# A change to a kernel

A Trainium2 kernel in raw Bass. Each change is traced through the code before it is run; then its result is given, and at the end why.

## The inputs

From the reference program:

~~~python
D_MODEL = 1024
BATCH = 1
SEQ = 128
DEPTH = 1
DEC_BATCH = 1
DEC_SEQ = 1024
PAST_LEN = 128
GRID_W = 64
GLA_HEADS = 4
GLA_KEY = D_MODEL // 2
GLA_VAL = D_MODEL
GLA_DK = GLA_KEY // GLA_HEADS
GLA_DV = GLA_VAL // GLA_HEADS
GATE_RANK = 16
GLA_TAU = 16.0
GLA_CHUNK = 64
S5_WIDTH = D_MODEL
S5_GROUP = 16
S5_GROUPS = S5_WIDTH // S5_GROUP
S5_STATE = 64
S5_CHUNK = 128
LRU_WIDTH = 3 * D_MODEL // 2
LRU_BLOCK = 128
LRU_BLOCKS = LRU_WIDTH // LRU_BLOCK
LRU_CONV = 4
LRU_C = 8.0
MLP_HIDDEN = 4 * D_MODEL
ALPHA = (2.0 * DEPTH) ** 0.25
BETA = (8.0 * DEPTH) ** -0.25
IN_WIDTHS = (GLA_KEY, GLA_KEY, GLA_VAL, GLA_VAL, 2 * GATE_RANK, S5_WIDTH, LRU_WIDTH, LRU_WIDTH, 3 * D_MODEL)
IN_COLS = sum(IN_WIDTHS)
kernel_name = "hybrid_gla_s5_rglru_flow_step"
F32 = jnp.float32
~~~

The reference program's inputs, by name, type and shape:

~~~text
x_prompt: float32 [1, 128, 1024]
x_sample: float32 [1, 1024, 1024]
state_gla: float32 [1, 1, 2, 4, 128, 256]
state_s5_re: float32 [1, 1, 2, 64, 64]
state_s5_im: float32 [1, 1, 2, 64, 64]
state_lru: float32 [1, 1, 2, 1536]
c: float32 [1, 1024]
c_ctx: float32 [1024]
w_ada: float32 [1, 1024, 6144]
b_ada: float32 [1, 6144]
w_in: float32 [1, 1024, 10272]
gla_w_gate: float32 [1, 2, 16, 512]
gla_b_gate: float32 [1, 2, 512]
gla_norm_g: float32 [1, 1024]
s5_lam_re: float32 [1, 2, 64, 64]
s5_lam_im: float32 [1, 2, 64, 64]
s5_log_step: float32 [1, 2, 64]
s5_b_re: float32 [1, 64, 64, 16]
s5_b_im: float32 [1, 64, 64, 16]
s5_c_re: float32 [1, 64, 16, 64]
s5_c_im: float32 [1, 64, 16, 64]
s5_d: float32 [1, 1024]
s5_w_glu: float32 [1, 1024, 1024]
lru_conv_w: float32 [1, 4, 1536]
lru_conv_b: float32 [1, 1536]
lru_w_a: float32 [1, 2, 12, 128, 128]
lru_b_a: float32 [1, 2, 1536]
lru_w_i: float32 [1, 2, 12, 128, 128]
lru_b_i: float32 [1, 2, 1536]
lru_lam: float32 [1, 2, 1536]
w_br_gla: float32 [1, 1024, 1024]
w_br_s5: float32 [1, 1024, 1024]
w_br_lru: float32 [1, 1536, 1024]
w_out: float32 [1, 1024, 1024]
ln1_g: float32 [1, 1024]
ln1_b: float32 [1, 1024]
ln2_g: float32 [1, 1024]
ln2_b: float32 [1, 1024]
w_mlp_in: float32 [1, 1024, 4096]
w_mlp_out: float32 [1, 4096, 1024]
~~~

## The kernel

This version passes the check below. Parts that the changes do not touch are left out, as marked.

~~~python
from contextlib import ExitStack
import numpy as np
import concourse.bass as bass
from concourse import mybir
F32 = mybir.dt.float32
F32R = mybir.dt.float32r
I32 = mybir.dt.int32
ALU = mybir.AluOpType
ACT = mybir.ActivationFunctionType
P = 128
D = 1024
KD = D // P
TC = 128
TS = 1024
T = TC + TS
NB = 3
BW = T // NB
GRID_W = 64
ROWS = TS // GRID_W
ALPHA = 2.0 ** 0.25
# ... lines 21 to 23 left out
DV = 256
RANK = 16
GLA_TAU = 16.0
GCH = 64
NPAIR = T // P
LBLK = 12
CONV = 4
LRU_C = 8.0
NMOD1 = 2 * KD
NROW = KD - 1
LXW = T + 6
LXC = 2
LXS = TC + 5
# ... lines 37 to 48 left out
UW = 1024
# ... lines 50 to 53 left out
    def __init__(self, eng, sem, i=0, per=0):
        self.eng, self.sem, self.base, self.per, self.n = eng, sem, i * per, per, 0
    def mark(self, ins):
        ins.then_inc(self.sem, 1)
        self.n += 1
# ... lines 59 to 73 left out
class Core:
    def __init__(self, nc, ctx, dram):
        self.nc, self.ctx, self.dram = nc, ctx, dram
        self.zero = ctx.enter_context(nc.sbuf_tensor("zero", [P, 1], F32))[:, 0:1]
        self.psum = ctx.enter_context(nc.psum_tensor("bank", [P, 8 * 512], F32))
        self.bank = [self.psum[:, i * 512:(i + 1) * 512] for i in range(8)]
        self.stage, self.sems = 1, []
    def sem(self, name):
        self.sems.append(self.nc.alloc_semaphore(name=f"stage{self.stage}_{name}"))
        return self.sems[-1]
# ... lines 84 to 88 left out
    def __init__(self, core, ctx, name, raw_width=UW):
        nc = core.nc
        self.core = core
# ... lines 92 to 105 left out
    def load(self, sync, u, par, src, width=UW):
# ... lines 107 to 146 left out
def modulate_and_lru(core, hhi, hlo, mod):
    nc, dram = core.nc, core.dram
    with ExitStack() as ctx:
        ctx.callback(core.end_stage)
        def sb(name, shape, dt=F32):
            return ctx.enter_context(nc.sbuf_tensor(name, shape, dt))
        def sem(name):
            return core.sem(name)
        NSR, NSC = 4, 5
        S = Stream(core, ctx, "lru")
        lw_raw = sb("lw_raw", [P, 4 * P])
# ... lines 158 to 165 stand in the diff
        s2 = sb("lru_s2", [P, LBLK, 2])
        acc = sb("lru_acc", [P, LBLK, 2])
        tiny = sb("lru_tiny", [P, 1])
        warm = sb("lru_warm", [P, 1])
        with ExitStack() as early:
            def tmp_sb(name, shape):
                return early.enter_context(nc.sbuf_tensor(name, shape, F32))
            x = tmp_sb("x", [P, KD, T])
            pos_r = tmp_sb("pos_r", [P, KD // 2, ROWS])
            pos_c = tmp_sb("pos_c", [P, KD // 2, GRID_W])
            crow = tmp_sb("crow", [P, 2, D])
            prod = tmp_sb("prod", [P, D])
            dot = tmp_sb("dot", [P, NROW, 2])
            wrow = [tmp_sb(f"wrow{s}", [P, D]) for s in range(NSR)]
# ... lines 180 to 188 left out
        at = [sb(f"at{d}", [P, T]) for d in range(2)]
        ht = [sb(f"ht{d}", [P, T]) for d in range(2)]
# ... lines 191 to 203 stand in the diff
        wrow_in = [sem(f"wrow_in{s}") for s in range(NSR)]
        wcol_in = [sem(f"wcol_in{s}") for s in range(NSC)]
# ... lines 206 to 213 stand in the diff
                sync.sem_inc(S.split_done, 2)
                def load_x(i):
# ... lines 216 to 220 left out
                def load_gates(i):
                    if i < LBLK:
# ... lines 223 to 233 stand in the diff
                    sync.dma_start(wrow[m % NSR][:], dram["w_ada_rows"][m]).then_inc(wrow_in[m % NSR], 16)
                def load_col(m):
                    if m >= NSC:
                        sync.wait_ge(col_used, m - NSC + 1)
                    sync.dma_start(wcol[m % NSC][:], dram["w_ada"][m]).then_inc(wcol_in[m % NSC], 16)
                def load_pixels(k):
                    sync.dma_start(x[:, k, :], dram["x_t"][k]).then_inc(x_in[k], 16)
                def store_y(i):
                    sync.wait_ge(y_done, i + 1)
                    sync.dma_start(dram["y_lru"][i + 1], y[:]).then_inc(y_out, 16)
                sync.dma_start(csilu[:], dram["cvec"]).then_inc(cvec_in, 16)
                load_col(0)
                sync.dma_start(crow[:].rearrange("p c d -> p (c d)"),
                               dram["crow"].rearrange("c d -> (c d)").partition_broadcast(P)).then_inc(crow_in, 16)
                for m in range(3):
                    load_row(m)
# ... lines 250 to 256 stand in the diff
                    load_pixels(k)
                load_row(4)
                load_col(5)
                load_row(5)
                load_col(6)
                load_pixels(3)
                load_row(6)
# ... lines 264 to 267 left out
                    load_pixels(k)
                load_col(8)
# ... lines 270 to 288 stand in the diff
                sync.wait_ge(y_out, 16 * LBLK)
            @block.gpsimd
            def _(pool):
# ... lines 292 to 300 left out
                for i in range(LBLK):
# ... lines 302 to 304 left out
                        S.split_lo(pool, 2 * i + 4, 0)
                    if i + 1 < LBLK:
# ... lines 307 to 320 stand in the diff
                        w = slice(k * P, (k + 1) * P)
# ... lines 322 to 331 stand in the diff
                    if i == 0:
                        pe.wait_ge(lo_done, KD * (b + 1))
                    if n >= 2:
                        pe.wait_ge(x_free, n - 1)
                    band(2 * i, b, core.bank[n % 2][:, 0:BW]).then_inc(x_mm, 1)
                def y_band(i, b):
                    if i:
# ... lines 339 to 345 stand in the diff
                        pe.wait_ge(xl_done, i + 1)
                    for g in range(first, first + count):
# ... lines 348 to 350 left out
                        if n >= 3:
                            pe.wait_ge(g_free, n - 2)
# ... lines 353 to 355 left out
                        pe.matmul(out, lw_lo[:, w], xc_hi[:, cols], start=False, stop=True).then_inc(g_mm, 1)
# ... lines 357 to 375 left out
            def _(act):
# ... lines 377 to 387 left out
                def evac_x(i, b):
# ... lines 389 to 395 left out
                    else:
                        c0 = LXS + b * BW - TC
# ... lines 398 to 444 left out
                for n in range(NB * KD):
                    b, k = divmod(n, KD)
                    act.wait_ge(h_done, n + 1)
                    act.activation(hhi[:, k, b * BW:(b + 1) * BW], h[n % 4][:], ACT.Copy).then_inc(hi_done, 1)
# ... lines 449 to 462 left out
                for i in range(LBLK):
# ... lines 464 to 476 left out
                    roots(i)
# ... lines 478 to 489 stand in the diff
                def coefficients():
                    dve.wait_ge(z_done, 2)
                    lam = params[:, :, PC_C:PC_C + 2]
                    st(dve.tensor_scalar(s1[:], z[:], 2.0, None, ALU.add))
# ... lines 494 to 506 left out
                    dve.sem_inc(c_done, 1)
                def convolve(i):
                    x = xc[i % 2]
                    dve.wait_ge(x_free, NB * (i + 1))
# ... lines 511 to 517 left out
                    ins.then_inc(conv_done, 1)
                    dve.wait_ge(conv_done, i + 1)
                def low_part(i):
                    dve.wait_ge(xh_done, i + 1)
# ... lines 522 to 553 left out
                def modulation():
                    dve.wait_ge(silu_done, 2)
                    for m in range(NROW):
                        dve.wait_ge(wrow_in[m % NSR], 16 * (m // NSR + 1))
                        for c in range(2):
                            ins = dve.scalar_tensor_tensor(prod[:], wrow[m % NSR][:], 1.0, crow[:, c, :], ALU.mult, ALU.mult,
                                                           accum_out=dot[:, m, c:c + 1])
                            ins.then_inc(row_used, 1)
                            dve.wait_ge(row_used, 2 * m + c + 1)
                    dve.wait_ge(small_in, 48)
                    for k in range(KD):
                        dve.wait_ge(x_in[k], 16)
                        xs = x[:, k, TC:].rearrange("p (r c) -> p r c", c=GRID_W)
                        dve.tensor_tensor(xs, xs, grid_table(pos_r, pos_c, k), ALU.add).then_inc(pos_done, 1)
                    bias = bada[:, 0:NMOD1].unsqueeze(2).to_broadcast([P, NMOD1, 2])
                    dve.wait_ge(col_used, NCOL)
                    st.mark(dve.tensor_tensor(mod[:, 0:NROW, :], dot[:], bias[:, 0:NROW], ALU.add))
                    st(dve.tensor_tensor(mod[:, NROW:NMOD1, :], core.bank[7][:, 0:2 * NCOL].rearrange("p (m c) -> p m c", c=2),
                                         bias[:, NROW:NMOD1], ALU.add))
                    st(dve.tensor_scalar(mod[:, KD:2 * KD, :], mod[:, KD:2 * KD, :], 1.0, None, ALU.add))
                    dve.wait_ge(pos_done, KD)
                    for n in range(NB * KD + 1):
                        if n < NB * KD:
                            b, k = divmod(n, KD)
                            if n >= 4:
                                dve.wait_ge(lo_done, n - 3)
                            lo, hi = b * BW, (b + 1) * BW
                            parts = [(0, lo, TC), (1, TC, hi)] if b == 0 else [(1, lo, hi)]
                            for c, x0, x1 in parts:
                                ins = dve.tensor_scalar(h[n % 4][:, x0 - lo:x1 - lo], x[:, k, x0:x1], mod[:, KD + k, c:c + 1],
                                                        mod[:, k, c:c + 1], ALU.mult, ALU.add)
                            ins.then_inc(h_done, 1)
                        if n:
                            b, k = divmod(n - 1, KD)
                            cols = slice(b * BW, (b + 1) * BW)
                            dve.wait_ge(hi_done, n)
                            dve.tensor_tensor(hlo[:, k, cols], h[(n - 1) % 4][:], hhi[:, k, cols].bitcast(F32),
                                              ALU.subtract).then_inc(lo_done, 1)
# ... lines 592 to 594 left out
                dve.sem_inc(zero_done, 1)
# ... lines 596 to 599 left out
                for i in range(LBLK):
# ... lines 601 to 604 left out
                    squares(i)
                    if i + 1 < LBLK:
# ... lines 607 to 618 stand in the diff
        ctx.callback(core.end_stage)
        def sb(name, shape, dt=F32):
            return ctx.enter_context(nc.sbuf_tensor(name, shape, dt))
        def sem(name):
            return core.sem(name)
        S = Stream(core, ctx, "gla")
# ... lines 625 to 641 left out
        ones = sb("ones", [P, P])
# ... lines 643 to 647 left out
        eps = sb("gla_eps", [P, 1])
# ... lines 649 to 656 left out
        y_out = [sem(f"y_out{b}") for b in range(NB)]
# ... lines 658 to 720 left out
        ITEM, FREED = {}, []
# ... lines 722 to 756 left out
        with nc.Block() as block:
# ... lines 758 to 822 left out
            def _(pe):
                def band(n):
                    u, b = divmod(n, NB)
                    if b == 0:
                        pe.wait_ge(S.split_done, u + 3)
                    if n >= 2:
                        pe.wait_ge(band_free, n - 1)
                    out = core.bank[n % 2][:, 0:BW]
                    cols = slice(b * BW, (b + 1) * BW)
                    for kk in range(KD):
                        w = slice(kk * P, (kk + 1) * P)
                        for x, (wts, r) in enumerate(((S.hi, hhi), (S.hi, hlo), (S.lo, hhi))):
                            mm = pe.matmul(out, wts[u % 2][:, w], r[:, kk, cols],
                                           start=(kk == 0 and x == 0), stop=(kk == KD - 1 and x == 2))
                    mm.then_inc(band_mm, 1)
                def item(key):
                    kind, h, d, x = key
                    n = ITEM[key]
                    if n >= 2:
                        on_dve, count = FREED[n - 2]
# ... lines 843 to 853 left out
                    elif kind == "value":
                        group = VALUES[h][x]
                        pe.wait_ge(band_free, NB * UNITS.index(("v", h, 1)) + group[-1] // NB + 1)
                        for y, n0 in enumerate(group):
                            for w in range(2):
                                c0 = y * DV + w * P
# ... lines 860 to 890 left out
                def outputs(h, s):
# ... lines 892 to 897 left out
                    for w in range(2):
# ... lines 899 to 901 left out
                        for c in inter:
                            half = c if d == 0 else 1 - c
                            t0 = n * P + half * GCH
# ... lines 905 to 1065 left out
            def _(dve):
# ... lines 1067 to 1095 left out
                def collect(h, s):
# ... lines 1097 to 1101 left out
                    psum = out_psum(s).rearrange("p (v t) -> p v t", v=2)
# ... lines 1103 to 1255 left out
def s5_and_gates(core, hhi, hlo):
    nc, dram = core.nc, core.dram
    with ExitStack() as ctx:
        ctx.callback(core.end_stage)
        def sb(name, shape, dt=F32):
            return ctx.enter_context(nc.sbuf_tensor(name, shape, dt))
        def sem(name):
            return core.sem(name)
# ... lines 1264 to 1270 left out
        S = Stream(core, ctx, "s5")
# ... lines 1272 to 1283 left out
        with ExitStack() as early:
            def tmp_sb(name, shape):
                return early.enter_context(nc.sbuf_tensor(name, shape, F32))
# ... lines 1287 to 1330 left out
        tab_in, y_out = [tab_in0, tab_in1], [y_out0, y_out1]
# ... lines 1332 to 1348 left out
        count = 2
# ... lines 1350 to 1359 left out
        with nc.Block() as block:
# ... lines 1361 to 1505 left out
            def _(pe):
                def band(n):
                    u, b = divmod(n, NB)
                    par = u % 2
                    if b == 0:
                        pe.wait_ge(S.split_done, u + 3)
                    if n >= 2:
                        pe.wait_ge(band_free, n - 1)
                    out = core.bank[n % 2][:, 0:BW]
                    cols = slice(b * BW, (b + 1) * BW)
                    for k in range(KD):
                        w = slice(k * P, (k + 1) * P)
                        for x, (wts, r) in enumerate(((S.hi, hhi), (S.hi, hlo), (S.lo, hhi))):
                            mm = pe.matmul(out, wts[par][:, w], r[:, k, cols],
                                           start=(k == 0 and x == 0), stop=(k == KD - 1 and x == 2))
                    mm.then_inc(band_done, 1)
# ... lines 1522 to 1732 left out
            def _(dve):
# ... lines 1734 to 1893 left out
                def states(n):
# ... lines 1895 to 1903 left out
                    dve.sem_inc(w_free, 1)
# ... lines 1905 to 1914 left out
                    dve.sem_inc(scan_done, 1)
# ... lines 1916 to 1925 left out
                    st.sync()
                    dve.sem_inc(rot_done, 1)
# ... lines 1928 to 1934 stand in the diff
        def sb(name, shape, dt=F32):
            return ctx.enter_context(nc.sbuf_tensor(name, shape, dt))
        def sem(name):
            return core.sem(name)
        USED0 = 9
        GLU, LRU, GLA_, S5_, OUT = range(5)
# ... lines 1941 to 1945 left out
        S = Stream(core, ctx, "mrg")
        yhi = sb("yhi", [P, LBLK, T], F32R)
# ... lines 1948 to 1956 stand in the diff
        yin_in = [sem(f"yin_in{s}") for s in range(4)]
        y_out = [sem(f"y_out{s}") for s in range(2)]
        gt_in = [sem(f"gt_in{s}") for s in range(2)]
        sq = yin_mem[:, 0:KD * BW].rearrange("p (k t) -> p k t", k=KD)
# ... lines 1961 to 1971 stand in the diff
                             "cent_done", "sq_done", "qs_done", "var_mm", "rs_done", "xh_done", "t_done", "h_hi", "lo_done",
                             "xa_done", "ahi_done", "alo_done", "out_done", "sum_s", "y_stored"))
        sd_s, ln_made = sem("sd_s"), sem("ln_made")
        x_in = [sem(f"x_in{m}") for m in range(KD)]
        WHI = [S.hi[0][:], S.hi[1][:]] + [yhi[:, n, 0:UW] for n in (8, 9, 10, 11, 0, 1)]
        WLO = [S.lo[0][:], S.lo[1][:]] + [ylo[:, n, 0:UW] for n in (8, 9, 10, 11, 0, 1)]
# ... lines 1978 to 2028 left out
        def band_cols(b):
            return slice(b * BW, (b + 1) * BW)
# ... lines 2031 to 2033 left out
        for ph, name, off in ((LRU, "y_lru", 1), (GLA_, "y_gla", 2), (S5_, "y_s5", 0)):
# ... lines 2035 to 2048 left out
        def fill_act(act, n, src=None, slot=None, f=None):
# ... lines 2050 to 2062 left out
            act.activation(dst, src, ACT.Copy).then_inc(hi_f, 1)
        def fill_dve(dve, n, src=None, slot=None, f=None):
# ... lines 2065 to 2072 left out
        with nc.Block() as block:
            @block.sync
            def _(sync):
                S.prime(sync)
                sync.sem_inc(used, USED0)
# ... lines 2078 to 2087 stand in the diff
                def lru_units(m):
# ... lines 2089 to 2109 stand in the diff
                    sync.wait_ge(filled, FILL[OUT] + m + 1)
                    sync.dma_start(x1[:, m, :], dram["x_t"][m]).then_inc(x_in[m], 16)
# ... lines 2112 to 2127 left out
                for b in range(NB):
                    for half in range(2):
                        ks = slice(half * KD // 2, (half + 1) * KD // 2)
                        sync.wait_ge(out_done, KD * b + KD // 2 * (half + 1))
                        sync.dma_start(dram["y"].rearrange("k p t -> p k t")[:, ks, band_cols(b)],
                                       x1[:, ks, band_cols(b)]).then_inc(y_stored, 16)
# ... lines 2134 to 2140 stand in the diff
                with pool.Fori(0, 4) as i:
                    for j in range(2):
# ... lines 2143 to 2148 left out
                for ph in (GLA_, S5_):
                    with pool.Fori(0, 4) as i:
# ... lines 2151 to 2156 stand in the diff
                                       ALU.subtract).then_inc(S.split_done, 1)
            @block.tensor
            def _(pe):
                def tile_product(ph, i, j):
                    order = ORDER[ph]
                    pe.wait_ge(S.bank_free[j], 12 * ph + 3 * i + 3)
                    for k, slot in enumerate(order):
# ... lines 2164 to 2169 left out
                        pe.wait_ge(filled, FILL[ph] + k + 1)
# ... lines 2171 to 2183 left out
                def ready(n):
# ... lines 2185 to 2190 left out
                    else:
                        eng, count = FREED[n - 6]
                        pe.wait_ge(act_free if eng == "act" else dve_free, count)
# ... lines 2194 to 2207 left out
                def visit(n):
                    kind, i, x, b, u = VISITS[n]
                    ready(n)
                    if kind == "out":
                        if x == 0:
                            pe.wait_ge(alo_done, EVAC[i, HG - 1, b])
                        products(n, range(HG), 0, HG - 1, HG * (x % 2), yhi[:, KD:], ylo[:, KD:])
                    else:
# ... lines 2216 to 2225 stand in the diff
                ready(1)
                products(1, range(KD - 1), 0, KD - 1, 0, yhi, ylo)
                products(0, [KD - 1], 0, KD - 1, 0, yhi, ylo)
                products(1, [KD - 1], 0, KD - 1, 0, yhi, ylo)
# ... lines 2230 to 2252 left out
            def _(act):
                def issue_s5(k):
# ... lines 2255 to 2266 stand in the diff
                for m in range(KD):
                    if m < 2:
                        act.wait_ge(filled, KD)
                    else:
                        act.wait_ge(y_out[m % 2], 16 * (m // 2))
# ... lines 2272 to 2278 left out
                    act.dma_start(dram["y_s5"][m], gt[m % 2][:]).then_inc(y_out[m % 2], 16)
# ... lines 2280 to 2283 left out
                def unit_hi(u):
# ... lines 2285 to 2291 left out
                    act.activation(WHI[SLOT[u]], S.raw[u % 2], ACT.Copy).then_inc(S.hi_done, 1)
# ... lines 2293 to 2327 left out
                def rstd(q):
                    act.wait_ge(var_mm, q + 1)
                    if q:
                        act.wait_ge(xh_done, KD * q)
                    act.activation(sd, core.bank[7][:, 0:BW], ACT.Ln, bias=eps[:, 0:1]).then_inc(sd_s, 1)
                    act.wait_ge(sd_s, q + 1)
                    act.activation(sd, sd, ACT.Exp, scale=-0.5).then_inc(rs_done, 1)
                def high(b, ks):
                    for k in ks:
                        act.wait_ge(xh_done, KD * b + k + 1)
# ... lines 2338 to 2341 left out
                    for k in ks:
                        act.wait_ge(t_done, KD * b + k + 1)
                        act.activation(yhi[:, k, band_cols(b)], sq[:, k, :], ACT.Copy).then_inc(h_hi, 1)
                def residual(b, k):
                    act.wait_ge(t_done, KD * b + k + 1)
                    xk = x1[:, k, band_cols(b)]
                    act.activation(xk, xk, ACT.Identity, scale=ga[:, k:k + 1], bias=ba[:, k:k + 1]).then_inc(xa_done, 1)
                def final(b, k):
                    act.wait_ge(xh_done, KD * (NB + b) + k + 1)
                    xk = x1[:, k, band_cols(b)]
                    act.activation(xk, xk, ACT.Identity, scale=lnp[:, 2, k:k + 1], bias=lnp[:, 3, k:k + 1]).then_inc(out_done, 1)
                for m in range(KD):
# ... lines 2354 to 2356 left out
                    act.wait_ge(merged_done, m + 1)
                    if m >= 4:
# ... lines 2359 to 2368 stand in the diff
                    if b == 2 and x == 0:
                        high(0, (6, 7))
# ... lines 2371 to 2410 left out
            def _(dve):
# ... lines 2412 to 2415 left out
                for m in range(KD):
                    dve.wait_ge(S.bank_free[m % 2], 3 * (m // 2) + 6)
                    gm = gt[m % 2][:]
                    tmp = x1[:, m % 2, :]
                    st(dve.tensor_tensor(tmp, yhi[:, m, :].bitcast(F32), ylo[:, m, :].bitcast(F32), ALU.add))
                    dve.tensor_tensor(gm, gm, tmp, ALU.mult).then_inc(glu_done, 1)
                    dve.wait_ge(glu_done, m + 1)
                    if m < 4:
# ... lines 2424 to 2436 stand in the diff
                    dve.wait_ge(used, USED0 + USED[ph] + k * (m + 1))
                    dve.wait_ge(gt_in[par], 16 * (4 * (ph - 1) + m // 2 + 1))
                    for b in range(NB):
                        cols = slice(b * BW, (b + 1) * BW)
                        bk, dst, g = core.bank[3 * par + b][:, 0:BW], x1[:, m, cols], gt[par][:, cols]
                        if ph == LRU:
                            ins = dve.tensor_tensor(dst, bk, g, ALU.mult)
                            ins.then_inc(S.bank_free[par], 1)
                        else:
                            st(dve.tensor_tensor(g, bk, g, ALU.mult))
                            dve.tensor_tensor(dst, dst, g, ALU.add).then_inc(S.bank_free[par], 1)
                    dve.wait_ge(S.bank_free[par], 3 * (4 * ph + m // 2) + 6)
# ... lines 2449 to 2459 stand in the diff
                    gated(GLA_, m)
# ... lines 2461 to 2466 stand in the diff
                    if m == KD - 2:
# ... lines 2468 to 2473 stand in the diff
                    m = VISITS[n][2]
                    dve.wait_ge(x_in[m], 16)
                    xs = x1[:, m, TC:].rearrange("p (r c) -> p r c", c=GRID_W)
                    dve.tensor_tensor(xs, xs, grid_table(pos_r, pos_c, m), ALU.add).then_inc(pos_added, 1)
                def add_sum(m, b, first):
                    xs = xsum[:, band_cols(b)]
# ... lines 2480 to 2483 left out
                def combine(n):
# ... lines 2485 to 2489 left out
                    dve.scalar_tensor_tensor(xk, xk, ALPHA, mt[n % 2], ALU.mult, ALU.add).then_inc(mixed, 1)
                    dve.wait_ge(mixed, n + 1)
                    add_sum(m, b, n % KD == 0)
                    if n % KD == KD - 1:
                        dve.sem_inc(xs_done, 1)
                def centre(q, b):
                    dve.wait_ge(mean_mm, q + 1)
# ... lines 2497 to 2500 left out
                def spread(q):
                    dve.wait_ge(sq_done, 2 * q + 2)
                    if q:
                        dve.wait_ge(var_mm, q)
                    for half in (4, 2):
                        st(dve.tensor_tensor(sq[:, 0:half], sq[:, 0:half], sq[:, half:2 * half], ALU.add))
                    dve.tensor_tensor(qs, sq[:, 0], sq[:, 1], ALU.add).then_inc(qs_done, 1)
                def scaled(q, b, k):
                    if k == 0:
                        dve.wait_ge(rs_done, q + 1)
                    xk = x1[:, k, band_cols(b)]
                    dve.tensor_tensor(xk, xk, sd, ALU.mult).then_inc(xh_done, 1)
                def low(b, k):
                    dve.wait_ge(h_hi, KD * b + k + 1)
                    dve.tensor_tensor(ylo[:, k, band_cols(b)], sq[:, k, :], yhi[:, k, band_cols(b)].bitcast(F32),
                                      ALU.subtract).then_inc(lo_done, 1)
                def evac_in(n):
# ... lines 2518 to 2525 stand in the diff
                    kind, i, m, b, u = VISITS[n]
# ... lines 2527 to 2529 left out
                    for c, c0, c1 in parts(b):
                        ins = dve.scalar_tensor_tensor(x1[:, m, c0:c1], core.bank[n % 6][:, c0 - b * BW:c1 - b * BW],
                                                       mod[:, 5 * KD + m, c:c + 1], x1[:, m, c0:c1], ALU.mult, ALU.add)
                    ins.then_inc(dve_free, 1)
                    if i == NHG - 1:
                        dve.wait_ge(dve_free, FREED[n][1])
                        add_sum(m, b, m == 0)
                        if m == KD - 1:
                            dve.sem_inc(xs_done, 1)
# ... lines 2539 to 2593 left out
def build(nc, dram):
    with ExitStack() as ctx:
        core = Core(nc, ctx, dram)
        mod = ctx.enter_context(nc.sbuf_tensor("mod", [P, 6 * KD, 2], F32))
        with ExitStack() as hctx:
            hhi = hctx.enter_context(nc.sbuf_tensor("hhi", [P, KD, T], F32R))
            hlo = hctx.enter_context(nc.sbuf_tensor("hlo", [P, KD, T], F32R))
            modulate_and_lru(core, hhi, hlo, mod)
# ... lines 2602 to 2609 stand in the diff
def tables():
    quarter = D // 4
# ... lines 2612 to 2621 left out
def layout(a):
# ... lines 2623 to 2625 left out
    part = [w_in[:, cols[n]:cols[n + 1]] for n in range(9)]
    q, k, v, r, glr, u, lx, ly, gates = part
# ... lines 2628 to 2635 stand in the diff
    ulx, uly, ug = units(lx, slice(None)), units(ly, slice(None)), units(gates, slice(None))
    out["lru_units"] = np.stack([ulx, uly], axis=1).reshape(2 * LBLK, P, UW)
    wa, wi = f["lru_w_a"][0], f["lru_w_i"][0]
    out["lru_w"] = np.ascontiguousarray(np.stack([wa[0], wi[0], wa[1], wi[1]], axis=1).transpose(0, 2, 1, 3)).reshape(LBLK, P, 4 * P)
    def rows(m):
        return m.reshape(-1, LBLK, P)
# ... lines 2642 to 2672 left out
    st = np.stack([f["state_s5_re"][0, 0], f["state_s5_im"][0, 0]])
# ... lines 2674 to 2698 left out
    arrays, dram = {}, {}
    for name, a in layout(inputs).items():
        arrays[f"in_{name}"] = a
        dram[name] = nc.dram_tensor(f"in_{name}", a.shape, mybir.dt.from_np(a.dtype), kind="ExternalInput").ap()
    for name, shape in SCRATCH.items():
        dram[name] = nc.dram_tensor(f"mid_{name}", shape, F32, kind="Internal").ap()
    for name, shape in OUTPUTS.items():
        dram[name] = nc.dram_tensor(f"out_{name}", shape, F32, kind="ExternalOutput").ap()
# ... lines 2707 to 2713 left out
~~~

## The check

Each version is built for the chip and then run in the instruction-level simulator with its race detector on. The run must end, and the outputs must be finite and agree with the reference within bounds. A version can fail by a data race, a semaphore race, a deadlock, NaN or inf, wrong values, a read of memory that it has not written, or a refusal by the build. The simulator fills memory that was never written with NaN and refuses most reads of bytes that still belong to an earlier tile.

## Change 1, to the kernel above

~~~diff
--- before.py
+++ after.py
@@ -158,8 +158,7 @@
         lw_hi = sb("lw_hi", [P, 4 * P], F32R)
         lw_lo = sb("lw_lo", [P, 4 * P], F32R)
         params = sb("lru_params", [P, LBLK, NPC])
-        ada = [sb(f"ada{s}", [P, UW]) for s in range(NB)]
-        bada = sb("bada", [P, 6 * KD])
+        bada = sb("bada", [P, NMOD1])
         csilu = sb("csilu", [P, KD, 2])
         z = sb("lru_z", [P, LBLK, 2])
         s1 = sb("lru_s1", [P, LBLK, 2])
@@ -191,13 +190,12 @@
         y = sb("lru_y", [P, T])
         fin = sb("lru_fin", [P, 2, LBLK])
         (params_in, lw_in, lw_hi_done, lw_done, zero_done, z_done, c_done, dve_s, act_s, x_mm, x_free, y_mm,
-         y_free, g_mm, g_free, ada_used, conv_done, xh_done, xl_done, tanh_done, s_done, f_done, b_done, dir_done, y_done,
-         y_out, fin_out, mod_done) = (
+         y_free, g_mm, g_free, conv_done, xh_done, xl_done, tanh_done, s_done, f_done, b_done, dir_done, y_done,
+         y_out, fin_out) = (
             sem(n) for n in (
                 "params_in", "lw_in", "lw_hi_done", "lw_done", "zero_done", "z_done", "c_done", "dve_s", "act_s",
-                "x_mm", "x_free", "y_mm", "y_free", "g_mm", "g_free", "ada_used", "conv_done", "xh_done", "xl_done",
-                "tanh_done", "s_done", "f_done", "b_done", "dir_done", "y_done", "y_out", "fin_out", "mod_done"))
-        ada_in = [sem(f"ada_in{s}") for s in range(NB)]
+                "x_mm", "x_free", "y_mm", "y_free", "g_mm", "g_free", "conv_done", "xh_done", "xl_done",
+                "tanh_done", "s_done", "f_done", "b_done", "dir_done", "y_done", "y_out", "fin_out"))
         cvec_in, small_in, crow_in, silu_done, row_used, col_used, pos_done, h_done, hi_done, lo_done = (
             sem(n) for n in ("cvec_in", "small_in", "crow_in", "silu_done", "row_used", "col_used", "pos_done", "h_done", "hi_done",
                              "lo_done"))
@@ -206,8 +204,6 @@
         x_in = [sem(f"x_in{k}") for k in range(KD)]
         GN = 4 * NB
         NCOL = NMOD1 - NROW
-        NLATE = 6 * KD - NMOD1
-        LATE_BANK = (3, 4, 7)
         with nc.Block() as block:
             @block.sync
             def _(sync):
@@ -223,11 +219,6 @@
                         if i:
                             sync.wait_ge(lw_done, i)
                         sync.dma_start(lw_raw[:], dram["lru_w"][i]).then_inc(lw_in, 16)
-                def load_ada(i):
-                    for a in range(NB * i, min(NB * i + NB, NLATE)):
-                        if i:
-                            sync.wait_ge(ada_used, a - NB + 1)
-                        sync.dma_start(ada[a % NB][:], dram["w_ada"][NCOL + a]).then_inc(ada_in[a % NB], 16)
                 def load_row(m):
                     if m >= NSR:
                         sync.wait_ge(row_used, 2 * (m - NSR + 1))
@@ -250,7 +241,7 @@
                     load_col(m + 1)
                 load_row(3)
                 load_col(4)
-                sync.dma_start(bada[:], dram["bada"]).then_inc(small_in, 16)
+                sync.dma_start(bada[:], dram["bada"][:, 0:NMOD1]).then_inc(small_in, 16)
                 sync.dma_start(pos_r[:], dram["pos_r"]).then_inc(small_in, 16)
                 sync.dma_start(pos_c[:], dram["pos_c"]).then_inc(small_in, 16)
                 for k in range(3):
@@ -270,19 +261,16 @@
                 load_y(0)
                 sync.dma_start(params[:, :, 0:PC_NEG], dram["lru_params"]).then_inc(params_in, 16)
                 load_gates(0)
-                load_ada(0)
                 load_x(1)
                 load_y(1)
                 load_x(2)
                 load_gates(1)
-                load_ada(1)
                 for i in range(LBLK):
                     if i:
                         store_y(i - 1)
                     load_y(i + 2)
                     load_x(i + 3)
                     load_gates(i + 2)
-                    load_ada(i + 2)
                 store_y(LBLK - 1)
                 sync.dma_start(dram["new_lru"], fin[:]).then_inc(fin_out, 16)
                 sync.wait_ge(fin_out, 16)
@@ -307,14 +295,8 @@
                         gates_lo(i + 1)
             @block.tensor
             def _(pe):
-                def late(a):
-                    pe.wait_ge(ada_in[a % NB], 16 * (a // NB + 1))
-                    c0 = BW + 2 * (a // NB)
-                    return [(core.bank[LATE_BANK[a % NB]][:, c0:c0 + 2], ada[a % NB][:, k * P:(k + 1) * P], csilu[:, k, :]) for k in range(KD)]
-                def band(u, b, out, a=NLATE):
+                def band(u, b, out):
                     cols = slice(b * BW, (b + 1) * BW)
-                    if a < NLATE:
-                        part = late(a)
                     if b == 0:
                         pe.wait_ge(S.split_done, u + 3)
                     for k in range(KD):
@@ -322,10 +304,6 @@
                         for n, (wts, r) in enumerate(((S.hi, hhi), (S.hi, hlo), (S.lo, hhi))):
                             mm = pe.matmul(out, wts[u % 2][:, w], r[:, k, cols],
                                            start=(k == 0 and n == 0), stop=(k == KD - 1 and n == 2))
-                        if a < NLATE:
-                            ins = pe.matmul(part[k][0], part[k][1], part[k][2], start=(k == 0), stop=(k == KD - 1))
-                    if a < NLATE:
-                        ins.then_inc(ada_used, 1)
                     return mm
                 def x_band(i, b):
                     n = NB * i + b
@@ -339,7 +317,7 @@
                         pe.wait_ge(y_free, NB * (i - 1) + min(b + 2, NB))
                         if b == NB - 1:
                             pe.wait_ge(g_free, GN * i)
-                    band(2 * i + 1, b, core.bank[2 + b][:, 0:BW], NB * (i - 1) + b if i else NLATE).then_inc(y_mm, 1)
+                    band(2 * i + 1, b, core.bank[2 + b][:, 0:BW]).then_inc(y_mm, 1)
                 def gates(i, first, count):
                     if first == 0:
                         pe.wait_ge(lw_done, i + 1)
@@ -478,12 +456,6 @@
                     if i + 1 < LBLK:
                         evac_y(i + 1)
                         act.activation(warm[:], tiny[:], ACT.Sigmoid)
-                act.wait_ge(ada_used, NLATE)
-                for b in range(NB):
-                    count = (NLATE - b + NB - 1) // NB
-                    act.activation(mod[:, NMOD1 + b:6 * KD:NB, :],
-                                   core.bank[LATE_BANK[b]][:, BW:BW + 2 * count].rearrange("p (m c) -> p m c", c=2),
-                                   ACT.Copy).then_inc(mod_done, 1)
             @block.vector
             def _(dve):
                 st = Chain(dve, dve_s)
@@ -607,12 +579,6 @@
                         low_part(i + 1)
                     scans(i)
                     combine(i)
-                dve.wait_ge(mod_done, NB)
-                rest = mod[:, NMOD1:6 * KD, :]
-                dve.tensor_tensor(rest, rest, bada[:, NMOD1:6 * KD].unsqueeze(2).to_broadcast([P, NLATE, 2]),
-                                  ALU.add).then_inc(mod_done, 1)
-                dve.wait_ge(mod_done, NB + 1)
-                dve.tensor_scalar(mod[:, 4 * KD:5 * KD, :], mod[:, 4 * KD:5 * KD, :], 1.0, None, ALU.add)
 def gla(core, hhi, hlo):
     nc, dram = core.nc, core.dram
     with ExitStack() as ctx:
@@ -1928,7 +1894,7 @@
                 for n in range(NBT):
                     output_weights(n)
                     states(n)
-def merge_and_mlp(core, mod, x1, xsum):
+def merge_and_mlp(core, mod, x1):
     nc, dram = core.nc, core.dram
     with ExitStack() as ctx:
         ctx.callback(core.end_stage)
@@ -1948,9 +1914,18 @@
         ylo = sb("ylo", [P, LBLK, T], F32R)
         yin_mem = sb("yin", [P, 4 * T])
         yin = [yin_mem[:, s * T:(s + 1) * T] for s in range(4)]
-        pos_r = sb("mrg_pos_r", [P, KD // 2, ROWS])
-        pos_c = sb("mrg_pos_c", [P, KD // 2, GRID_W])
-        pos_in, pos_done = sem("pos_in"), sem("pos_done")
+        scr = sb("mrg_scr", [P, 3 * D])
+        crow, wrow = scr[:, 0:2 * D], scr[:, 2 * D:3 * D]
+        junk = core.psum[:, 6 * 512:8 * 512]
+        NLATE = 6 * KD - NMOD1
+        dot, bada = sb("mrg_dot", [P, NLATE, 2]), sb("mrg_bada", [P, NLATE])
+        crow_in, crow_silu, row_in, row_used, bada_in = (
+            sem(n) for n in ("crow_in", "crow_silu", "row_in", "row_used", "bada_in"))
+        xsum, asq = scr[:, 0:T], scr[:, T:T + BW]
+        grids = scr[:, T + BW:T + BW + KD // 2 * (ROWS + GRID_W)]
+        pos_r = grids[:, 0:KD // 2 * ROWS].rearrange("p (k n) -> p k n", k=KD // 2)
+        pos_c = grids[:, KD // 2 * ROWS:].rearrange("p (k n) -> p k n", k=KD // 2)
+        pos_in = sem("pos_in")
         gt = [sb(f"gt{s}", [P, T]) for s in range(2)]
         (used, filled, hi_f, glu_done, dve_s, merged_done) = (
             sem(n) for n in ("used", "filled", "hi_f", "glu_done", "dve_s", "merged_done"))
@@ -1961,11 +1936,12 @@
         mt = [yin_mem[:, (KD + n) * BW:(KD + n + 1) * BW] for n in range(2)]
         qs, sd = (yin_mem[:, (KD + 2 + n) * BW:(KD + 3 + n) * BW] for n in range(2))
         rl = gt
-        asq = sb("mlp_sq", [P, BW])
-        ones, eps = sb("ln_ones", [P, P]), sb("ln_eps", [P, 1])
-        lnp = sb("ln_params", [P, 4, KD])
-        ga, ba = sb("ln_ga", [P, KD]), sb("ln_ba", [P, KD])
-        gmod, bmod = sb("ln_gm", [P, KD, 2]), sb("ln_bm", [P, KD, 2])
+        eps = sb("ln_eps", [P, 1])
+        small = scr[:, 2 * D - 2 * P:]
+        ones = small[:, 0:P]
+        lnp = small[:, P:P + 4 * KD].rearrange("p (n k) -> p n k", n=4)
+        ga, ba = (small[:, P + n * KD:P + (n + 1) * KD] for n in (4, 5))
+        gmod, bmod = (small[:, P + n * KD:P + (n + 2) * KD].rearrange("p (k c) -> p k c", c=2) for n in (6, 8))
         (ln_in, const_done, vis_mm, act_free, dve_free, mixed, pos_added, xs_done, mean_mm, cent_done, sq_done, qs_done, var_mm,
          rs_done, xh_done, t_done, h_hi, lo_done, xa_done, ahi_done, alo_done, out_done, sum_s, y_stored) = (
             sem(n) for n in ("ln_in", "const_done", "vis_mm", "act_free", "dve_free", "mixed", "pos_added", "xs_done", "mean_mm",
@@ -2078,10 +2054,6 @@
                 with sync.Fori(0, 4) as i:
                     for j in range(2):
                         S.load(sync, 2 * i + j, j, dram["w_glu"][bass.ds(2 * i + j, 1)].rearrange("a p n -> (a p) n"))
-                sync.dma_start(pos_r[:], dram["pos_r"]).then_inc(pos_in, 16)
-                sync.dma_start(pos_c[:], dram["pos_c"]).then_inc(pos_in, 16)
-                for n, name in enumerate(("ln1_g", "ln1_b", "ln2_g", "ln2_b")):
-                    sync.dma_start(lnp[:, n, :], dram[name]).then_inc(ln_in, 16)
                 def tile_of(src, idx, q, par):
                     sync.wait_ge(S.bank_free[par], 3 * q + 3)
                     sync.dma_start(gt[par][:], dram[src][bass.ds(idx, 1)].rearrange("a p n -> (a p) n")).then_inc(gt_in[par], 16)
@@ -2089,21 +2061,37 @@
                     w = dram["w_br_lru"][bass.ds(m, 1)].rearrange("a p n -> (a p) n")
                     S.load(sync, UNIT[LRU] + 2 * m, 0, w[:, 0:UW])
                     S.load(sync, UNIT[LRU] + 2 * m + 1, 1, w[:, UW:UW + 4 * P], 4 * P)
+                def load_row(a, used_rows):
+                    if used_rows is not None:
+                        sync.wait_ge(row_used, used_rows)
+                    sync.dma_start(wrow, dram["w_ada_rows"][bass.ds(NROW + a, 1)].rearrange("a p n -> (a p) n")).then_inc(row_in, 16)
                 lru_units(0)
                 for s in range(2):
                     sync.wait_ge(y_out[s], 16 * (KD // 2))
                 tile_of("gates", 2 * KD, 4, 0)
+                load_row(0, None)
+                load_row(1, 2)
                 lru_units(1)
                 tile_of("gates", 2 * KD + 1, 4, 1)
+                load_row(2, 4)
+                load_row(3, 6)
                 with sync.Fori(1, 4) as i:
                     for j in range(2):
                         lru_units(2 * i + j)
                         tile_of("gates", 2 * KD + 2 * i + j, 4 + i, j)
-                for ph, w, src, t0 in ((GLA_, "w_br_gla", "gates", 0), (S5_, "w_br_s5", "gates", KD)):
+                        for x in range(2):
+                            load_row(4 * i + 2 * j + x, 8 * i + 4 * j + 2 * x)
+                for ph, w, src, t0, a0 in ((GLA_, "w_br_gla", "gates", 0, 2 * KD), (S5_, "w_br_s5", "gates", KD, 3 * KD)):
                     with sync.Fori(0, 4) as i:
                         for j in range(2):
                             S.load(sync, UNIT[ph] + 2 * i + j, j, dram[w][bass.ds(2 * i + j, 1)].rearrange("a p n -> (a p) n"))
                             tile_of(src, t0 + 2 * i + j, 4 * ph + i, j)
+                            load_row(a0 + 2 * i + j, 2 * a0 + 4 * i + 2 * j)
+                sync.wait_ge(row_used, 2 * NLATE)
+                sync.dma_start(pos_r, dram["pos_r"]).then_inc(pos_in, 16)
+                sync.dma_start(pos_c, dram["pos_c"]).then_inc(pos_in, 16)
+                for n, name in enumerate(("ln1_g", "ln1_b", "ln2_g", "ln2_b")):
+                    sync.dma_start(lnp[:, n, :], dram[name]).then_inc(ln_in, 16)
                 def load(u):
                     S.load(sync, u, u % 2, source(u))
                 def load_x(m):
@@ -2134,7 +2122,6 @@
                 sync.wait_ge(y_stored, 32 * NB)
             @block.gpsimd
             def _(pool):
-                pool.memset(ones[:], 1.0 / D).then_inc(const_done, 1)
                 pool.memset(eps[:], LN_EPS).then_inc(const_done, 1)
                 def split(u, par, q, used_at, width=UW):
                     S.split(pool, u, par, q, None, width, (used, used_at + USED0))
@@ -2151,6 +2138,8 @@
                         for j in range(2):
                             extra = 4 if ph == GLA_ and j == 0 else 0
                             split(UNIT[ph] + 2 * i + j, j, UNIT[ph] // 2 + i, USED[ph] + 16 * i + 8 * j - 8 + extra)
+                pool.wait_ge(row_used, 2 * NLATE)
+                pool.memset(ones, 1.0 / D).then_inc(const_done, 1)
                 for u in range(U0, END):
                     pool.wait_ge(S.hi_done, u + 1)
                     pool.tensor_tensor(WLO[SLOT[u]], S.raw[u % 2], WHI[SLOT[u]].bitcast(F32),
@@ -2216,10 +2205,10 @@
                         products(n, range(KD), 0, KD - 1, 0, yhi, ylo)
                 def mean(q, b):
                     pe.wait_ge(xs_done, q + 1)
-                    pe.matmul(core.bank[6][:, 0:BW], ones[:], xsum[:, band_cols(b)], start=True, stop=True).then_inc(mean_mm, 1)
+                    pe.matmul(core.bank[6][:, 0:BW], ones, xsum[:, band_cols(b)], start=True, stop=True).then_inc(mean_mm, 1)
                 def variance(q):
                     pe.wait_ge(qs_done, q + 1)
-                    pe.matmul(core.bank[7][:, 0:BW], ones[:], qs, start=True, stop=True).then_inc(var_mm, 1)
+                    pe.matmul(core.bank[7][:, 0:BW], ones, qs, start=True, stop=True).then_inc(var_mm, 1)
                 pe.wait_ge(const_done, 2)
                 ready(0)
                 products(0, range(KD - 1), 0, KD - 1, 0, yhi, ylo)
@@ -2255,12 +2244,16 @@
                     act.dma_start(yin[k % 4][:], dram["y_d"][k * P:(k + 1) * P].rearrange("p t c -> p (t c)")).then_inc(yin_in[k % 4], 16)
                 for k in range(4):
                     issue_s5(k)
+                act.dma_start(crow, dram["crow"].rearrange("c d -> (c d)").partition_broadcast(P)).then_inc(crow_in, 16)
+                act.dma_start(bada[:], dram["bada"][:, NMOD1:6 * KD]).then_inc(bada_in, 16)
                 for k in range(KD):
                     if k >= 2 and k + 2 < KD:
                         act.wait_ge(filled, k - 1)
                         issue_s5(k + 2)
                     act.wait_ge(yin_in[k % 4], 16 * (k // 4 + 1))
                     fill_act(act, None, turned(yin[k % 4]), k, k)
+                act.wait_ge(crow_in, 16)
+                act.activation(crow, crow, ACT.Silu).then_inc(crow_silu, 1)
                 for n in range(4):
                     act.wait_ge(filled, n + 5)
                     issue(act, n)
@@ -2359,10 +2352,10 @@
                         act.wait_ge(used, last_use(S5_, m))
                     fill_act(act, None, x1[:, m, :], m, FILL[OUT] + m)
                 act.wait_ge(const_done, 2)
-                act.wait_ge(ln_made, 1)
                 act.wait_ge(filled, FILL[OUT])
                 unit_hi(U0 + 2)
                 unit_hi(U0 + 3)
+                act.wait_ge(ln_made, 1)
                 for n in range(NB * KD):
                     mix(n)
                     b, x = divmod(n, KD)
@@ -2424,13 +2417,26 @@
                         fill_dve(dve, m)
                 for n in range(4, 12):
                     fill_dve(dve, n)
-                dve.wait_ge(ln_in, 64)
-                st.mark(dve.tensor_scalar(ga[:], lnp[:, 0, :], ALPHA, None, ALU.mult))
-                st.mark(dve.tensor_scalar(ba[:], lnp[:, 1, :], ALPHA, None, ALU.mult))
-                st.mark(dve.tensor_tensor(gmod[:], mod[:, 4 * KD:5 * KD, :], lnp[:, 0, :].unsqueeze(2).to_broadcast([P, KD, 2]), ALU.mult))
-                st(dve.tensor_tensor(bmod[:], mod[:, 4 * KD:5 * KD, :], lnp[:, 1, :].unsqueeze(2).to_broadcast([P, KD, 2]), ALU.mult))
-                st(dve.tensor_tensor(bmod[:], bmod[:], mod[:, 3 * KD:4 * KD, :], ALU.add))
-                dve.sem_inc(ln_made, 1)
+                def dots(a):
+                    if a == 0:
+                        dve.wait_ge(crow_silu, 1)
+                    dve.wait_ge(row_in, 16 * a + 16)
+                    for c in range(2):
+                        dve.scalar_tensor_tensor(junk, wrow, 1.0, crow[:, c * D:(c + 1) * D], ALU.mult, ALU.mult,
+                                                 accum_out=dot[:, a, c:c + 1]).then_inc(row_used, 1)
+                        dve.wait_ge(row_used, 2 * a + c + 1)
+                def modulation():
+                    dve.wait_ge(bada_in, 16)
+                    st(dve.tensor_tensor(mod[:, NMOD1:6 * KD, :], dot[:], bada[:].unsqueeze(2).to_broadcast([P, NLATE, 2]), ALU.add))
+                    st(dve.tensor_scalar(mod[:, 4 * KD:5 * KD, :], mod[:, 4 * KD:5 * KD, :], 1.0, None, ALU.add))
+                def norm_vectors():
+                    dve.wait_ge(ln_in, 64)
+                    st.mark(dve.tensor_scalar(ga, lnp[:, 0, :], ALPHA, None, ALU.mult))
+                    st.mark(dve.tensor_scalar(ba, lnp[:, 1, :], ALPHA, None, ALU.mult))
+                    st.mark(dve.tensor_tensor(gmod, mod[:, 4 * KD:5 * KD, :], lnp[:, 0, :].unsqueeze(2).to_broadcast([P, KD, 2]), ALU.mult))
+                    st(dve.tensor_tensor(bmod, mod[:, 4 * KD:5 * KD, :], lnp[:, 1, :].unsqueeze(2).to_broadcast([P, KD, 2]), ALU.mult))
+                    st(dve.tensor_tensor(bmod, bmod, mod[:, 3 * KD:4 * KD, :], ALU.add))
+                    dve.sem_inc(ln_made, 1)
                 def gated(ph, m):
                     k = len(ORDER[ph])
                     par = m % 2
@@ -2449,11 +2455,14 @@
                     if ph == S5_:
                         dve.sem_inc(merged_done, 1)
                 for m in range(KD):
+                    dots(2 * m)
+                    dots(2 * m + 1)
                     if m == KD - 1:
                         for n in range(12, 20):
                             fill_dve(dve, n)
                     gated(LRU, m)
                 for m in range(KD):
+                    dots(2 * KD + m)
                     if m == KD - 1:
                         for n in range(24, 28):
                             fill_dve(dve, n)
@@ -2461,6 +2470,9 @@
                     if m < 4:
                         fill_dve(dve, 20 + m)
                 for m in range(KD):
+                    dots(3 * KD + m)
+                    if m == KD - 1:
+                        modulation()
                     gated(S5_, m)
                     if m < 4:
                         fill_dve(dve, None, x1[:, m, :], m, FILL[OUT] + m)
@@ -2468,6 +2480,7 @@
                         for n in range(4, KD - 1):
                             fill_dve(dve, None, x1[:, n, :], n, FILL[OUT] + n)
                 fill_dve(dve, None, x1[:, KD - 1, :], KD - 1, FILL[OUT] + KD - 1)
+                norm_vectors()
                 dve.wait_ge(pos_in, 32)
                 su = Chain(dve, sum_s)
                 def add_grid(n):
@@ -2518,8 +2531,8 @@
                     kind, i, j, b, u = VISITS[n]
                     dve.wait_ge(ahi_done, EVAC[i, j, b])
                     r = rl[j % 2][:, band_cols(b)]
-                    st(dve.tensor_tensor(asq[:], r, r, ALU.mult))
-                    dve.tensor_tensor(ylo[:, KD + j, band_cols(b)], asq[:], yhi[:, KD + j, band_cols(b)].bitcast(F32),
+                    st(dve.tensor_tensor(asq, r, r, ALU.mult))
+                    dve.tensor_tensor(ylo[:, KD + j, band_cols(b)], asq, yhi[:, KD + j, band_cols(b)].bitcast(F32),
                                       ALU.subtract).then_inc(alo_done, 1)
                     dve.wait_ge(alo_done, EVAC[i, j, b])
                 def evac_out(n):
@@ -2602,8 +2615,7 @@
             gla(core, hhi, hlo)
             s5_and_gates(core, hhi, hlo)
         x1 = ctx.enter_context(nc.sbuf_tensor("x1", [P, KD, T], F32))
-        xsum = ctx.enter_context(nc.sbuf_tensor("xsum", [P, T], F32))
-        merge_and_mlp(core, mod, x1, xsum)
+        merge_and_mlp(core, mod, x1)
 def units(w, tiles):
     k, m = w.shape
     return np.ascontiguousarray(w.reshape(k // P, P, m // P, P).transpose(2, 1, 0, 3)).reshape(m // P, P, k)[tiles]
@@ -2628,8 +2640,9 @@
     out = tables()
     out["cvec"] = np.ascontiguousarray(np.stack([f["c_ctx"], f["c"][0]], axis=1).reshape(KD, P, 2).transpose(1, 0, 2))
     out["bada"] = np.ascontiguousarray(f["b_ada"][0].reshape(6 * KD, P).T)
-    out["w_ada"] = units(f["w_ada"][0], slice(NROW, None))
-    out["w_ada_rows"] = np.ascontiguousarray(f["w_ada"][0][:, 0:NROW * P].T).reshape(NROW, P, D)
+    out["w_ada"] = units(f["w_ada"][0], slice(NROW, NMOD1))
+    rows_t = np.ascontiguousarray(f["w_ada"][0].T).reshape(6 * KD, P, D)
+    out["w_ada_rows"] = np.concatenate([rows_t[0:NROW], rows_t[NMOD1:]])
     out["crow"] = np.ascontiguousarray(np.stack([f["c_ctx"], f["c"][0]]))
     x = np.concatenate([f["x_prompt"][0], f["x_sample"][0]], axis=0)
     out["x_t"] = np.ascontiguousarray(x.T).reshape(KD, P, T)
~~~

### Trace

1. Hunks in the diff's order.
 - Stage one drops `ada` and shrinks `bada` to [P, NMOD1].
 - It drops semaphores `ada_used`, `mod_done`, `ada_in`, and the constants `NLATE` and `LATE_BANK`.
 - It drops `load_ada`, loads `bada` from columns 0:16, and drops the late matmuls in banks 3, 4 and 7, the final ACT copies and the DVE tail that finished `mod`.
 - Merge loses the `xsum` argument and gains `scr` [P, 3072], holding `crow`, `wrow`, `xsum`, `asq`, `grids`, `small`; also `junk` (banks 6 and 7), `dot`, `bada`, and five semaphores.
 - `ones`, `lnp`, `ga`, `ba`, `gmod`, `bmod` become views of `small`.
 - Sync gains `load_row`; the `pos_r`, `pos_c` and `lnp` loads move behind `row_used`.
 - Pool's `memset` of `ones` moves behind the same wait.
 - PE operands lose `[:]`. ACT loads `crow`, applies Silu, and moves its `ln_made` wait.
 - DVE gains `dots`, `modulation`, `norm_vectors`.
 - The layout gives `w_ada` 9 units and `w_ada_rows` 7 + 32 rows.

2. Stage-one removals: does any wait outlive its increments? Every printed `ada_in`, `ada_used` and `mod_done` wait goes with its increment. `NCOL` = 16 - 7 = 9 stays, and `w_ada` slice(7, 16) has 9 units, which `load_col(0..8)` reads. `bias = bada[:, 0:NMOD1]` fits 16 columns. `band` keeps its `return mm`. Nothing is left hanging.

3. Row indices. `NLATE` = 48 - 16 = 32. `bass.ds(NROW + a, 1)` runs from 7 to 38, and the concatenation has 39 rows, with row 7 + a holding original row 16 + a. `dot[:, a]` therefore matches `mod[:, NMOD1 + a]`. In the Fori from 1, i=1, j=0, x=0 gives a=4 with wait 8; i=3, j=1, x=1 gives a=15 with wait 30. GLA starts at a=16 with wait 32; S5 ends at a=24+6+1=31 with wait 48+12+2=62. Each wait is 2a, so row a lands only after both dots of row a-1.

4. `wrow` has one slot. Can two DMAs share `row_in` in flight? Row a is issued after `row_used` 2a, and `dots(a-1)` has already passed `row_in` 16a by then. Only one is outstanding, so 16a+16 is unambiguous. Both increments of `row_used` come from DVE, each waited upon (`2 * a + c + 1`) before the next.

5. Could the interleaving stall? Sync holds `lru_units(1)` behind `load_row(1, 2)`, needing `dots(0)`. DVE reaches that after its GLU work and `fill_dve` 4 to 11, whose GLU units sync issued earlier. `dots(1)` then precedes `gated(LRU, 0)`, whose weights and gate tile came before `load_row(0)`. `tile_of(..., 4, 1)` wants `bank_free[1]` at 15, reached by GLU m=7 (3*3+6). `load_row(3, 6)` wants `dots(2)`, after `gated(LRU, 0)`, which does not need anything behind it on sync.
 Middle: i=1, j=0 wants bank_free[0] 3*5+3=18, given by `gated(LRU, 0)` (3*4+6); row 4 wants `dots(3)`, which precedes `gated(LRU, 1)`, whose units are loaded.
 GLA i=0, j=0 wants 3*8+3=27, given by LRU m=6 (3*7+6); its row 16 follows `dots(15)`. Last: row 31 wants `dots(30)`, before `gated(S5_, 6)`. The bodies of `fill_dve` and of the splits are left out, but the printed order has no cycle.

6. `junk` legality. `core.psum[:, 3072:4096]` is 1024 fp32 words, a DVE write of 4-byte elements, which the Trainium skill's PSUM page allows. The inputs `wrow` and `crow` are both SBUF from partition 0, so the quadrant hazard of the Vector page does not arise. Does another engine use banks 6 or 7 then? `gated` uses banks 3*par+b, at most 5; `mean` and `variance` use 6 and 7 only after `xs_done` or `qs_done`, both from DVE after all dots. That closes.

7. `crow`: DMA, then `act.wait_ge(crow_in, 16)`, Silu in place, `crow_silu`, and DVE waits for it at a=0. `bada_in` guards `bada`. The `dot` writes are complete through the `row_used` waits before `modulation`. `mod` from 16 on is rebuilt at S5 m=7; `norm_vectors` reads it later on DVE, behind the `st(...)` calls. ACT waits `ln_made` before `mix`. The order holds.

8. Now the layout of `scr`, in columns.
 - `crow` 0:2048, `wrow` 2048:3072.
 - `xsum` 0:1152, `asq` 1152:1536.
 - `grids` starts at T + BW = 1536 and has 4 * (16 + 64) = 320 columns: 1536:1856.
 - `pos_r` 1536:1600, `pos_c` 1600:1856.
 - `small` starts at 2*1024 - 256 = 1792. `ones` 1792:1920, `lnp` 1920:1952, `ga` 1952:1960, `ba` 1960:1968, `gmod` 1968:1984, `bmod` 1984:2000.
 The old uses, `crow` and `wrow`, end at `row_used` 64. But do the new ones stay apart from each other? `pos_c` ends at 1856 and `ones` begins at 1792: 64 columns are shared. They are `pos_c[:, 3, :]` (1600 + 192 = 1792) and `ones[:, 0:64]`.

9. Does anything order the writers? Sync: `sync.wait_ge(row_used, 2 * NLATE)`, then the DMAs of `pos_r` and `pos_c`, incrementing `pos_in`. Pool: `pool.wait_ge(row_used, 2 * NLATE)`, then `pool.memset(ones, 1.0 / D)`, incrementing `const_done`. Both leave on row_used = 64. `pos_in` is waited on by DVE at 32, after `norm_vectors`; no printed Pool line before the memset waits on it. No printed sync line before the DMA waits on `const_done`, which is waited on by PE and ACT. The two writes to columns 1792:1856 are unordered on every schedule.

10. What follows if they land either way? With the DMA last, `ones` holds position values in its first 64 columns, and `mean` gives wrong sums for 64 output partitions. With the memset last, `pos_c` for its fourth index reads 1/1024. Either order spoils values, and both tiles are live through the same visits: DVE reads `pos_c` in `add_grid`, PE reads `ones`. The values are finite, but the unordered overlap is met before any output is compared.

11. The remaining views: `lnp` at 1920 up is clear of `grids` and below 2048. `xsum` and `asq` are written by DVE, which itself waited on `row_used` after each of the dots that read `crow`. `eps` has its own tensor, and `const_done` still totals 2. No other fault appears.

12. Weighing: rows, semaphores, issue order and PSUM use trace cleanly. The one fault is certain: `pos_c` by DMA and `ones` by Pool write the same 64 columns of `scr`, released by the same `row_used` value with nothing between them. The race detector should report this write against write; wrong values would be the consequence behind it. The forecast is a data race.

Verdict before the run: it fails with a data race (chance of passing: 3 in 100).

### Result

The version failed with a data race.

~~~text
RaceCondition: Single-core race (core 0)
WRITE(mrg_scr) without proper synchronization with prior op WRITE(mrg_scr) which is Pool instruction #288, but this WRITE is only synchronized with Pool instructions through #287. The current op is SDMA packets on HWDGE queue of SP (qSPDynamicHW) engines 0,1,2,3,4,5,6,7,8,9,10,11,12,13,14,15 (#744 on engine 0).
Prior Instruction I-16696 :  PL Memset wait:S[stage4_row_used]>=64 out=[dt.float32@mrg_scr_set+1792:[[3072, 128], [1, 128]]] mode=Const constant=981467136  update:S[stage4_const_done]++1
Current Instruction I-16344 :  SP DMACopy out=[dt.float32@mrg_scr_set+1600:[[3072, 128], [1, 256]]] in=[dt.float32@in_pos_c_set:[[256, 128], [1, 256]]] queue=qSPDynamicHW mode=Copy oob_is_err=True cce_op=AluOpType.bypass single_packet=False ant_dge_precooked=True  update:S[stage4_pos_in]+=16
~~~

## Trying a fix

Steps 8 and 9 found this fault: Pool's memset of `ones` at `mrg_scr`+1792 and SP's DMA of `pos_c`, 256 columns from +1600, share 64 columns. Both follow `row_used` 64; neither waits for the other. Both values stay live, so `small` needs separate columns, not another wait.

~~~diff
--- before.py
+++ after.py
@@ -1938,5 +1938,5 @@
         rl = gt
         eps = sb("ln_eps", [P, 1])
-        small = scr[:, 2 * D - 2 * P:]
+        small = scr[:, 2 * D - P:]
         ones = small[:, 0:P]
         lnp = small[:, P:P + 4 * KD].rearrange("p (n k) -> p n k", n=4)
~~~

`small` now starts at 1920, past the end of `grids` at 1856. `ones` takes 1920:2048 and the remaining vectors end at 2128, below 3072, so no space is added. The vectors from 2048 up now reuse `wrow`, but their DMAs and DVE writes follow all 64 `row_used` increments, which in turn follow the last `row_in` wait. The failure came after every dot; a fault in the later normalisation is the remaining risk. Chance of passing: 91 in 100.

The patched version passed the check.

The patch cures the fault: the check passes with `ones` at 1920:2048, clear of `grids`. It adds no wait and gives up no part of the change; no other place needs mending. One clause of the forecast is false: not all 64 `row_used` increments follow the last `row_in` wait. In `dots(31)` that wait precedes the last two, and the 64th is what Pool and SP await. The patched version was not run on a chip.

## Why change 1 failed

The rule comes from the code and the message: two writers of the same bytes need an ordering. An order between the two writes alone would not help here: if both land before either value is read, the later one overwrites the other. Whether a wait could have kept the two lifetimes apart rests on left-out lines, so the try's "not another wait" is shown only for such an order. Before the change `ones`, `pos_r` and `pos_c` were tensors of their own, so their writers needed no order. A chip would be harmed: the Trainium skill's overview page has engines running in parallel, synchronised only by semaphores, and the overlap spoils values whichever write lands last (not run).

The trace in hindsight. The trace's forecast was right. Step 8 decided it by laying out `scr` in columns, and step 9 found no order between the two writers; both hold. Step 5 admits that the bodies of `fill_dve` and the splits are left out, and step 6 judges banks 6 and 7 from printed lines alone. The patched version keeps the row loads, `junk` and the semaphore counts and passes, which settles those doubts for the simulator only. The wrong values of step 10 were not seen in a run, and its claim that both tiles are live through the same visits rests on the left-out calls of `add_grid` and `mean`.

To carry over. When separate tiles are merged into views of one scratch buffer, write the start and end column of every view and check each overlapping pair for disjoint lifetimes, with the last use ordered before the next write, by a wait where the code does not already order them.
